# A change to a kernel

A Trainium2 kernel in raw Bass. Each change is traced through the code before it is run; then its result is given, and at the end why.

## The inputs

From the reference program:

~~~python
D_MODEL = 1024
BATCH = 1
SEQ = 1024
DEPTH = 1
CHUNK = 64
D_MIX = D_MODEL
W_GROUP = D_MIX // 4
GMLP_GROUPS = 4
GMLP_DG = W_GROUP // GMLP_GROUPS
GMLP_CHUNK = 128
DSA_HEADS = 4
DSA_HEAD_DIM = W_GROUP // DSA_HEADS
IDX_HEADS = 8
IDX_DIM = 32
DSA_TOPK = 256
DSA_QBLK = 128
POOL_GROUPS = 4
POOL_DG = W_GROUP // POOL_GROUPS
POOL_WINDOWS = (2, 4, 8, 16)
SWA_HEADS = 4
SWA_KV_HEADS = 2
SWA_HEAD_DIM = W_GROUP // SWA_HEADS
SWA_WINDOW = 128
REL_BUCKETS = 32
REL_MAX_DIST = 1024
D_FF = 2816
CONV_WIDTH = 3
EPS = 1e-6
NEG_INF = -1e30
IN_WIDTHS = (2 * W_GROUP,
             W_GROUP, W_GROUP, W_GROUP,
             IDX_HEADS * IDX_DIM, IDX_DIM, IDX_HEADS,
             W_GROUP,
             W_GROUP,
             SWA_KV_HEADS * SWA_HEAD_DIM,
             SWA_KV_HEADS * SWA_HEAD_DIM)
N_IN = (2 * W_GROUP + 3 * W_GROUP + IDX_HEADS * IDX_DIM + IDX_DIM + IDX_HEADS
        + W_GROUP + W_GROUP + 2 * SWA_KV_HEADS * SWA_HEAD_DIM)
def setup_inputs(seed: int = 0) -> dict:
    key = jax.random.key(seed)
    ks = jax.random.split(key, 20)
    def nrm(k, shape, s):
        return jax.random.normal(k, shape, jnp.float32) * s
    return {
        "x": nrm(ks[0], (BATCH, SEQ, D_MODEL), 1.0),
        "c": nrm(ks[1], (BATCH, D_MODEL), 1.0),
        "w_ada": nrm(ks[2], (DEPTH, D_MODEL, 6 * D_MODEL), 0.5 * D_MODEL ** -0.5),
        "b_ada": nrm(ks[3], (DEPTH, 6 * D_MODEL), 0.01),
        "norm1_g": 1.0 + nrm(ks[4], (DEPTH, D_MODEL), 0.02),
        "norm2_g": 1.0 + nrm(ks[5], (DEPTH, D_MODEL), 0.02),
        "w_in": nrm(ks[6], (DEPTH, D_MODEL, N_IN), D_MODEL ** -0.5),
        "gmlp_ws": nrm(ks[7], (DEPTH, GMLP_GROUPS, GMLP_CHUNK, GMLP_CHUNK), GMLP_CHUNK ** -0.5),
        "gmlp_bs": 1.0 + nrm(ks[8], (DEPTH, GMLP_GROUPS, GMLP_CHUNK), 0.02),
        "pool_w": nrm(ks[9], (DEPTH, POOL_GROUPS, POOL_DG, POOL_DG), POOL_DG ** -0.5),
        "pool_scale": 0.5 + nrm(ks[10], (DEPTH, W_GROUP), 0.1),
        "swa_sinks": nrm(ks[11], (DEPTH, SWA_HEADS), 0.5),
        "rel_bias": nrm(ks[12], (REL_BUCKETS, DSA_HEADS + SWA_HEADS), 0.5),
        "mix_out_g": 1.0 + nrm(ks[13], (DEPTH, D_MIX), 0.02),
        "w_out": nrm(ks[14], (DEPTH, D_MIX, D_MODEL), D_MIX ** -0.5),
        "ffn_w_up": nrm(ks[15], (DEPTH, D_MODEL, 2 * D_FF), D_MODEL ** -0.5),
        "ffn_conv_w": nrm(ks[16], (DEPTH, CONV_WIDTH, D_FF), CONV_WIDTH ** -0.5),
        "ffn_conv_b": nrm(ks[17], (DEPTH, D_FF), 0.01),
        "ffn_w_down": nrm(ks[18], (DEPTH, D_FF, D_MODEL), D_FF ** -0.5),
        "final_g": 1.0 + nrm(ks[19], (D_MODEL,), 0.02),
    }
def setup_inputs(seed=0):
    import zlib
    import numpy as np
    out = dict(_drawn_inputs(seed))
    spreads = {}
    factors = {'b_ada': 3.544,
     'norm1_g': 5.956,
     'norm2_g': 8.0,
     'gmlp_bs': 8.0,
     'swa_sinks': 8.0,
     'mix_out_g': 8.0,
     'ffn_conv_b': 8.0,
     'final_g': 2.83}
    for name, (base, spread) in spreads.items():
        noise = np.random.default_rng([zlib.crc32(name.encode()), seed]).standard_normal(out[name].shape)
        drawn = base * np.exp(spread * noise) if base else spread * noise
        out[name] = __import__('jax').numpy.asarray(drawn.astype(out[name].dtype))
    for name, factor in factors.items():
        out[name] = (out[name] * factor).astype(out[name].dtype)
    return out
~~~

## The kernel

This version passes the check below. Parts that the changes do not touch are left out, as marked.

~~~python
from contextlib import ExitStack
import numpy as np
import concourse.bass as bass
from concourse import mybir
F32 = mybir.dt.float32
F32R = mybir.dt.float32r
ALU = mybir.AluOpType
ACT = mybir.ActivationFunctionType
AX = mybir.AxisListType.X
P = 128
D = 1024
S = 1024
KD = D // P
NBLK = S // P
HALF = 512
HB = HALF // P
# ... lines 17 to 29 left out
U_QI, U_KIWI, U_Q, U_K, U_V, U_C, U_DQ, U_DK, U_DV, U_A = 0, 2, 3, 5, 7, 9, 11, 13, 14, 15
N_IN = 19
# ... lines 32 to 34 left out
N_UNITS = N_IN + N_HALF
WI_COL = 32
TOP_BLOCKS = range(2, NBLK)
LATE_BLOCKS = range(HB, NBLK)
# ... lines 39 to 48 left out
def build(nc, a, out):
    with ExitStack() as ctx:
# ... lines 51 to 54 left out
        RA, RB, RC, RD, RE, RG, RH = 0, 65536, 98304, 131072, 155648, 163840, 180736
# ... lines 56 to 93 left out
        cond = at("cond", [P, D], RB + 28672)
# ... lines 95 to 107 left out
        w_ada0 = at("w_ada0", [P, 2, 2, D], RD)
# ... lines 109 to 113 left out
        diag_y = at("diag_y", [P, 4, HB, P], RE)
# ... lines 115 to 130 left out
        ident = small("ident", [P, P])
# ... lines 132 to 143 left out
        ada = small("ada", [P, 48])
# ... lines 145 to 161 left out
        ps = ctx.enter_context(nc.psum_tensor("ps", [P, 8, 512], F32))
# ... lines 163 to 168 left out
        def backwards(ap):
            *dims, (step, n) = ap.ap
            return bass.AP(tensor=ap.tensor, offset=ap.offset + step * (n - 1), ap=[*dims, [-step, n]])
# ... lines 172 to 180 left out
        ada_summed = sem("ada_summed")
# ... lines 182 to 222 left out
        v_out = sem("v_out")
# ... lines 224 to 275 left out
        def link(eng, s, ins):
            chain[s.name] = chain.get(s.name, 0) + 1
            ins.then_inc(s, 1)
            eng.wait_ge(s, chain[s.name])
        def half_base(h):
            return N_IN + N_HALF * h
# ... lines 282 to 288 left out
        N_SEQ = N_IN + 2 * N_HALF
        N_FIRST = 4
        DOT_UNIT = 5
# ... lines 292 to 296 left out
        Y_BANKS = (0, 1, 6, 7)
        ADA_UNIT = 3
        EARLY = [b for b in TOP_BLOCKS if b not in LATE_BLOCKS]
        TOP_STEPS = N_IN - DOT_UNIT
        early_steps = {step: 2 if step < DOT_STEPS else 4 if step < DOT_STEPS + 2 else 3
                       for step in range(1, TOP_STEPS)}
        assert sum(early_steps.values()) == ROUNDS
        N1 = KD
        def w_of(n):
            at_ = {0: 0, 1: 1, N_FIRST: 2}.get(n)
# ... lines 307 to 309 left out
        def bank_of(n):
            return 2 * (n if n < N_FIRST else n % 2)
        def turned_through(I):
            return sum(-(-(J // HEADS + 1) // 4) for J in range(I + 1))
        def q_place(b):
            return 2 * (b // HB) + b % 2
# ... lines 316 to 325 left out
        def _(sp):
            sp.dma_start(cond[:], a["c"].partition_broadcast(P)).then_inc(c_loaded, 16)
# ... lines 328 to 330 left out
            for name, dst in (("b_ada", b_ada), ("norm_g", norm_g), ("ident", ident)):
                sp.dma_start(dst[:], a[name]).then_inc(first_params_loaded, 16)
            w = a["w"].rearrange("u p k c -> u p (k c)")
            def load(n):
                if n >= 2:
                    sp.wait_ge(w_lo_ready, n - 1)
                sp.dma_start(w_raw[:, n % 2], w[n]).then_inc(w_loaded[n % 2], 16)
            wa = a["w_ada"].rearrange("(c p) d -> p c d", p=P)
            def load_ada(i):
                if i >= 2:
                    sp.wait_ge(ada_summed, 2 * (i - 1))
                for j in range(2):
                    sp.dma_start(w_ada0[:, i % 2, j], wa[:, KD * j + i]).then_inc(ada_w_first[i], 16)
            load_ada(0)
            load_ada(1)
            load(0)
            load(1)
            sp.dma_start(rel[:], a["rel_bias"]).then_inc(rel_loaded, 16)
            sp.dma_start(onehot[:], a["onehot"]).then_inc(rel_loaded, 16)
            for name, dst in (("mix_g", mix_g), ("fin_g", fin_g), ("conv_w", conv_w), ("gm_b", gm_b),
                              ("ws_t", ws_t), ("pool_c", pool_c)):
                sp.dma_start(dst[:], a[name]).then_inc(params_loaded, 16)
            sp.dma_start(sinks[:], a["sinks"].partition_broadcast(P)).then_inc(params_loaded, 16)
            sp.dma_start(pool_s[:], a["pool_s"].partition_broadcast(P)).then_inc(params_loaded, 16)
            load_ada(2)
            load(2)
            load_ada(3)
            load(3)
            for i in range(4, KD):
                load_ada(i)
            load(4)
            load(5)
            sp.wait_ge(unit_done, 2)
            for n in range(ADA_UNIT, N_IN):
                if N_FIRST <= n < N_IN - 2:
                    load(n + 2)
                for c in (16 + 2 * (n - ADA_UNIT), 17 + 2 * (n - ADA_UNIT)):
                    if c >= 18:
                        sp.wait_ge(ada_rest_summed, c - 17)
                    sp.dma_start(w_ada1[:, c % 2], wa[:, c]).then_inc(ada_w_rest[c % 2], 16)
            load(N_IN)
            load(N_IN + 1)
            sp.wait_ge(ada_rest_summed, 32)
            sp.wait_ge(bias_row_stored, 16)
            sp.dma_start(swa_bias[:], bass.AP(tensor=f_dram, offset=HEADS * (S + P), ap=[[1, P], [S + P, HEADS], [1, 2 * P]])).then_inc(swa_table_loaded, 16)
            sp.dma_start(pool_w[:], a["pool_w"]).then_inc(pool_w_loaded, 16)
            sp.wait_ge(unit_done, N_IN)
            for b in range(2):
                load_queries(sp, b)
            for h in range(2):
                nb = half_base(h)
                with sp.Fori(1 - h, N_HALF // 2, 1) as i:
                    for j in range(2):
                        sp.wait_ge(w_lo_ready, nb + j - 1 + 2 * i)
                        sp.dma_start(w_raw[:, (nb + j) % 2], w[N_IN + j + 2 * i]
                                     ).then_inc(w_loaded[(nb + j) % 2], 16)
            for n in range(N_SEQ, N_SEQ + 2):
                sp.wait_ge(w_lo_ready, n - 1)
                sp.dma_start(w_raw[:, n % 2], w[0]).then_inc(w_loaded[n % 2], 16)
        @block.gpsimd
        def _(pool):
            def w_lo_unit(slot, ready, i=None):
                pool.wait_ge(w_hi_ready, ready)
                pool.tensor_tensor(r(w_lo[:, slot]), w_raw[:, slot], w_hi[:, slot],
                                   ALU.subtract).then_inc(w_lo_ready, 1)
            def lo(n):
                hi_t, lo_t = w_of(n)
# ... lines 398 to 401 left out
            def doubled(src, win, dst, row):
                plink(pool.tensor_tensor(dst[row:P, 2 * win - 1:], src[row:P, 2 * win - 1:],
                                         src[row:P, win - 1:16 + S - win], ALU.add))
            def pool_out(tile, row, sums, win):
                rows = slice(row, row + 64)
                plink(pool.tensor_tensor(sums[rows, 16:32], sums[rows, 16:32], pool_c[rows, tile], ALU.mult))
                plink(pool.tensor_scalar(sums[rows, 32:], sums[rows, 32:], 1.0 / win, None, ALU.mult))
# ... lines 409 to 412 left out
            for n in range(N_FIRST):
# ... lines 414 to 416 left out
            pool.wait_ge(w_lo_ready, N_FIRST)
            pool.memset(ws_t[64:128, :, 0:64], 0.0).then_inc(consts_set, 1)
            pool.wait_ge(consts_set, 4)
            lo(N_FIRST)
            def ada_products(n):
                for c in (16 + 2 * (n - ADA_UNIT), 17 + 2 * (n - ADA_UNIT)):
                    pool.wait_ge(ada_w_rest[c % 2], 16 * (n - ADA_UNIT + 1))
                    t = w_ada1[:, c % 2]
                    pool.tensor_tensor(t, t, cond[:], ALU.mult).then_inc(ada_weighted, 1)
# ... lines 426 to 430 left out
            ada_products(ADA_UNIT)
            query_key_lo(U_Q)
            for n in range(N_FIRST, N_IN):
# ... lines 434 to 464 left out
            pool.wait_ge(unit_done, N_IN)
            sink_column(0)
            sink_column(1)
            lo(N_IN + 1)
# ... lines 469 to 471 left out
            def masked_bias(I):
# ... lines 473 to 475 left out
                pool.tensor_tensor(bias_m[:, I % 2, 0:P * (b + 1)],
                                   backwards((bias_1 if b >= HB else bias_0)[:, hd, 0:P * (b + 1)]),
                                   score[:, SC[b]:SC[b] + P * (b + 1)], ALU.add).then_inc(bias_and_mask, 1)
            for b in range(NBLK):
# ... lines 480 to 485 left out
                pool.tensor_tensor(gm_sq[:, b % 2], vn[:, b], vn[:, b], ALU.mult).then_inc(ln_centred, 1)
# ... lines 487 to 489 left out
            for h in range(2):
# ... lines 491 to 497 left out
                for I in range(HEADS * max(2, HB * h) + 2 * h, HEADS * HB * (h + 1)):
                    masked_bias(I)
                pairs(nb, N_OUT // 2)
                for g, nf, nu, nd, f0 in group_bases(h):
# ... lines 502 to 509 left out
                    if h == 0 and g == 2:
                        tables_ready(1)
                        for I in range(HEADS * HB, HEADS * HB + 2):
# ... lines 513 to 515 left out
        def _(act):
            def split_hi(slot, ready_sem, ready, used):
# ... lines 518 to 520 left out
                act.activation(r(w_hi[:, slot]), w_raw[:, slot], ACT.Copy).then_inc(w_hi_ready, 1)
            def hi(n):
                rs, rv = raw_ready(n)
                act.wait_ge(rs, rv)
                if n > N_FIRST:
                    act.wait_ge(unit_done, n - 1)
                act.activation(r(w_of(n)[0]), w_raw[:, n % 2], ACT.Copy).then_inc(w_hi_ready, 1)
            def hi_in(n, i, step=2):
                rs, rv = raw_ready(n)
                split_hi(n % 2, rs, rv + 8 * step * i, n - 1 + step * i)
            act.wait_ge(c_loaded, 16)
            act.activation(cond[:], cond[:], ACT.Silu).then_inc(cond_ready, 1)
            for n in range(KD):
                act.wait_ge(x_loaded[n // 2], 16)
                if n >= 2:
                    act.wait_ge(squares_added, n - 1)
                act.activation(sq_x[:, n % 2], x_sb[:, n], ACT.Square, scale=D ** -0.5).then_inc(squares_ready, 1)
            def root(m, bank, blocks=HB):
                act.wait_ge(mean_square, m + 1)
                act.activation(root_s[:, 0:blocks], ps[:, bank, 0:blocks], ACT.Sqrt, bias=eps[:]).then_inc(root_ready, 1)
            root(0, 4, NBLK)
            hi(0)
# ... lines 543 to 554 stand in the diff
                    act.activation(r(hi_t(g)), tmp[:, g % 2], ACT.Identity, bias=bias(g)).then_inc(norm_hi, 1)
            def h_tile(g):
                act.wait_ge(norm_scaled, g + 1)
                act.activation(r(h_hi[:, g]), h_t[:, g % 2], ACT.Identity, bias=mod[:, g:g + 1]).then_inc(norm_hi, 1)
            h_tile(0)
            hi(3)
            for g in range(1, KD):
                h_tile(g)
            act.wait_ge(bias_row_stored, 16)
            hi(N_FIRST)
            def relus(quad):
                for i in range(4 * quad, 4 * quad + 4):
                    n = DOTS[i][2]
                    act.wait_ge(dots_done, i + 1)
                    act.activation(ps[:, 4 + i % 4, 0:n], ps[:, 4 + i % 4, 0:n], ACT.Relu,
                                   scale=IDX_DIM ** -0.5).then_inc(relu_ready, 1)
                b = DOTS[i][0]
                if b + 2 < NBLK and DOTS[i + 1][0] != b:
                    stack_queries(b + 2)
            def v_evac(g):
# ... lines 575 to 581 stand in the diff
                                  qi_dram.ap()[part].rearrange("h d s -> d h s")[:, :, P * b:P * b + P]
                                  ).then_inc(qi_loaded[b % 2], 16)
            def evac(n):
                act.wait_ge(unit_done, n + 1)
                src = ps[:, bank_of(n):bank_of(n) + 2].rearrange("p b c -> p (b c)")
                f = ACT.Copy
                if n == U_KIWI:
                    for j in range(2):
                        act.activation(r(ki_st[IDX_DIM * j:IDX_DIM * j + IDX_DIM]), src[0:IDX_DIM], ACT.Copy)
                    dst = kiwi[:]
                elif n < U_KIWI:
                    dst = r(qi_hi[:, n])
                elif n < U_V:
                    if n > U_Q:
                        act.wait_ge(qk_lo_ready, n - U_Q)
                    dst = qk_f[:]
                elif n < U_C:
                    dst = stage[n - U_V][:]
                elif n < U_DQ:
                    dst = zc[n - U_C][:, 16:]
                elif n < U_DK:
                    dst = dq[:, n - U_DQ]
                elif n == U_DK:
                    dst = dk[:]
                elif n == U_DV:
                    dst = stage[2][:]
                else:
                    dst, f = za_t[:, n - U_A], ACT.Gelu_apprx_tanh
                act.activation(dst, src, f).then_inc(unit_out, 1)
                if U_Q <= n < U_V:
                    act.wait_ge(unit_out, n + 1)
                    if n > U_Q:
                        act.wait_ge(qk_stored, 32 * (n - U_Q))
                    act.activation(r(qk_hi[:]), qk_f[:], ACT.Copy).then_inc(qk_hi_ready, 1)
            def ada_sums(n):
                for c in (16 + 2 * (n - ADA_UNIT), 17 + 2 * (n - ADA_UNIT)):
                    act.wait_ge(ada_weighted, c - 15)
                    t = w_ada1[:, c % 2]
                    act.activation(t, t, ACT.Copy, accum_out=ada[:, c:c + 1]).then_inc(ada_rest_summed, 1)
            def store_index_queries(n):
                act.wait_ge(unit_out, n + 1)
                act.wait_ge(qi_lo_ready, n + 1)
                for part, t in enumerate((qi_hi, qi_lo)):
                    act.dma_start(qi_dram.ap()[part, 4 * n:4 * n + 4].rearrange("h d s -> (h d) s"),
                                  t[:, n]).then_inc(qi_stored, 16)
            evac(0)
            evac(1)
            store_index_queries(0)
            evac(U_KIWI)
            store_index_queries(1)
            evac(U_Q)
            hi(N_FIRST + 1)
# ... lines 634 to 640 stand in the diff
                step = n - DOT_UNIT
                if 0 <= step < DOT_STEPS:
                    relus(2 * step)
                if U_Q < n <= U_V:
                    act.wait_ge(qk_lo_ready, n - U_Q)
                    for part, t in enumerate((qk_hi, qk_lo)):
                        act.dma_start(qk_dram.ap()[part, 2 * (n - 1 - U_Q):2 * (n - U_Q)].rearrange("h d s -> (h d) s"),
                                      t[:]).then_inc(qk_stored, 16)
                if n == U_V + 1:
                    act.wait_ge(qk_stored, 128)
# ... lines 651 to 666 stand in the diff
            hi(N_IN + 1)
            act.dma_start(bias_0[:], bias_rows).then_inc(table_loaded, 16)
            for b in range(NBLK):
                c0 = P if b == 0 else 0
                act.wait_ge(swa_max, b + 1)
                lg = logit[:, b % 2]
                for h in range(HEADS):
                    act.activation(lg[:, h, c0:], lg[:, h, c0:], ACT.Exp, bias=sm_neg[:, b % 3, h:h + 1],
                                   accum_out=sm_sum[:, b % 3, h:h + 1]).then_inc(swa_exp, 1)
                for j in range(2):
                    act.wait_ge(swa_turned, 2 * b + j + 1)
                    if b >= 2 and j == 0:
                        act.wait_ge(swa_product, b - 1)
                    src = ps[:, 6 if j == 0 else 1].rearrange("p (h c) -> p h c", h=4)
                    if c0:
                        act.activation(p_t[:, b % 2, 4 * j + 1:4 * j + 4:2], src[:, 1::2], ACT.Copy).then_inc(swa_probs, 1)
                    else:
                        act.activation(p_t[:, b % 2, 4 * j:4 * j + 4], src, ACT.Copy).then_inc(swa_probs, 1)
            act.wait_ge(ln_var_ready, NBLK)
            act.activation(st2[:, 0:32], st[:, 0:32], ACT.Sqrt, bias=eps[:], scale=1.0 / 64).then_inc(ln_root_ready, 1)
            n_pt = [0]
            for h in range(2):
                nb = half_base(h)
                def exps(i):
                    b = HB * h + i // 2
                    for e in range(2):
# ... lines 693 to 696 left out
                        act.activation(lg, lg, ACT.Exp, bias=sm_neg[:, b % 2, hd:hd + 1],
                                       accum_out=sm_sum[:, b % 2, hd:hd + 1]).then_inc(dsa_exp, 1)
                def probs_back(i):
                    b = HB * h + i // 2
                    for e in range(2):
                        I = HEADS * b + 2 * (i % 2) + e
                        for t in range(0, b + 1, 4):
# ... lines 704 to 707 left out
                            act.activation(p_t[:, I % 2, t:t + m],
                                           ps[:, 6 if n_pt[0] % 2 == 0 else 1].rearrange("p (h c) -> p h c", h=4)[:, 0:m],
                                           ACT.Copy).then_inc(dsa_probs, 1)
                            n_pt[0] += 1
                def y_squares(b):
# ... lines 713 to 719 left out
                    for m in range(4):
                        at_ = 4 * (b % HB) + m
                        act.activation(junk[:, m], y[:, b, W * m:W * m + W], ACT.Square,
                                       accum_out=st[:, at_:at_ + 1]).then_inc(y_squares_ready, 1)
# ... lines 724 to 731 left out
                for i in range(2 * HB):
                    probs_back(i)
                    if i in (0, 2):
                        b = HB * h + i // 2
# ... lines 736 to 739 left out
                    if i % 2 == 0 and i > 0:
                        y_squares(HB * h + i // 2 - 1)
                    if i + 1 < 2 * HB:
                        exps(i + 1)
                y_squares(HB * h + HB - 1)
# ... lines 745 to 751 left out
                for g in range(KD):
                    act.wait_ge(y_turned, KD * h + g + 1)
                    act.activation(r(y_hi[:, g]), ps[:, Y_BANKS[g % 4]], ACT.Copy, scale=mix_g[:, g:g + 1]).then_inc(norm_hi, 1)
# ... lines 755 to 772 left out
                for g, nf, nu, nd, f0 in group_bases(h):
                    F = 2 + NF * h + f0
                    with act.Fori(0, nf // 2, 1) as i:
                        for u in range(2):
# ... lines 777 to 779 left out
                            act.activation(conv_in[:, u, 0:2], halo[:, f0 + u + 2 * i], ACT.Copy).then_inc(halo_in, 1)
# ... lines 781 to 783 left out
                            act.activation(conv_in[:, u, 2:], ps[:, u], ACT.Copy)
                            act.activation(halo[:, f0 + u + 2 * i], ps[:, u, HALF - 2:], ACT.Copy).then_inc(conv_in_ready, 1)
# ... lines 786 to 788 left out
                            act.wait_ge(act_ready, f + 1)
                            act.activation(r(act_hi[:, u + 2 * i]), act_f[:, u], ACT.Copy).then_inc(act_hi_ready, 1)
                    if h == 0 and g == 2:
                        for b in range(HB, HB + 2):
                            load_queries(act, b)
                    column_loop(nd, J + 8 + 8 * g, s0 if g == 2 else 0)
            root(4, FIN_BANK)
            results(1)
            act.wait_ge(out_stored, 16 * 2 * KD)
        @block.vector
        def _(dve):
            def vlink(ins):
                link(dve, dve_chain, ins)
            def add_squares(n0, count, ring, acc):
                for n in range(n0, n0 + count):
                    dve.wait_ge(squares_ready, n + 1)
                    dve.tensor_tensor(acc, acc, ring[:, n % 2], ALU.add).then_inc(squares_added, 1)
                    dve.wait_ge(squares_added, n + 1)
            def root(m, diag, blocks=HB):
                dve.wait_ge(root_ready, m + 1)
                vlink(dve.reciprocal(root_r[:, 0:blocks], root_s[:, 0:blocks]))
                dve.tensor_tensor(diag.rearrange("p (t c) -> p t c", c=P),
# ... lines 811 to 822 stand in the diff
                vlink(dve.scalar_tensor_tensor(out=scale_g[:, 0, i:i + 1], in0=ada[:, KD + i:KD + i + 1],
                                               scalar=b_scale[:, i:i + 1], in1=norm_g[:, 0, i:i + 1],
                                               op0=ALU.add, op1=ALU.mult))
            def scaled(i):
                if i >= 2:
                    dve.wait_ge(norm_lo, i - 1)
                    dve.wait_ge(norm_hi, i - 1)
                dve.scalar_tensor_tensor(out=h_t[:, i % 2], in0=x_sb[:, i], scalar=scale_g[:, 0, i:i + 1], in1=rms_x[:],
                                         op0=ALU.mult, op1=ALU.mult).then_inc(norm_scaled, 1)
            def rest(i):
                dve.wait_ge(norm_hi, i + 1)
                dve.scalar_tensor_tensor(out=r(h_lo[:, i]), in0=h_t[:, i % 2], scalar=mod[:, i:i + 1], in1=h_hi[:, i],
                                         op0=ALU.add, op1=ALU.subtract).then_inc(norm_lo, 1)
            vlink(dve.memset(sum_x[:], 0.0))
            add_squares(0, KD, sq_x, sum_x[:])
# ... lines 838 to 856 stand in the diff
                    dve.wait_ge(norm_lo, n0)
                make(0).then_inc(norm_scaled, 1)
                for g in range(count):
                    if g + 1 < count:
                        if g >= 1:
                            dve.wait_ge(norm_lo, n0 + g)
                        make(g + 1).then_inc(norm_scaled, 1)
                    dve.wait_ge(norm_hi, n0 + g + 1)
                    lo_, hi_ = lo_t(g)
                    dve.scalar_tensor_tensor(out=r(lo_), in0=tmp[:, g % 2], scalar=shift(g), in1=hi_,
                                             op0=ALU.add, op1=ALU.subtract).then_inc(norm_lo, 1)
            for n in range(2):
                dve.wait_ge(unit_out, n + 1)
                dve.tensor_tensor(r(qi_lo[:, n]), ps[:, 2 * n:2 * n + 2].rearrange("p b c -> p (b c)"), qi_hi[:, n],
                                  ALU.subtract).then_inc(qi_lo_ready, 1)
            dve.wait_ge(unit_out, U_KIWI + 1)
            dve.tensor_tensor(r(ki_st[2 * IDX_DIM:]), ps[0:IDX_DIM, bank_of(U_KIWI):bank_of(U_KIWI) + 2].rearrange("p b c -> p (b c)"),
                              ki_st[0:IDX_DIM], ALU.subtract).then_inc(ki_lo_ready, 1)
            dve.wait_ge(wi_turned, 1)
            dve.tensor_scalar(wis[:], ps[:, 6, 0:48].rearrange("p (b h) -> p b h", b=6), IDX_HEADS ** -0.5, None,
                              ALU.mult).then_inc(wi_scaled, 1)
            dve.wait_ge(wi_scaled, 1)
            def accumulate(quad):
                for i in range(4 * quad, 4 * quad + 4):
                    b, k0, n, h = DOTS[i]
                    dst = score[:, SC[b] + k0:SC[b] + k0 + n]
                    wgt = wis[:, b - 2, h:h + 1]
                    dve.wait_ge(relu_ready, i + 1)
                    if h == 0:
                        dve.tensor_scalar(dst, ps[:, 4 + i % 4, 0:n], wgt, None, ALU.mult).then_inc(scores_added, 1)
                    else:
                        dve.wait_ge(scores_added, i)
                        dve.scalar_tensor_tensor(out=dst, in0=ps[:, 4 + i % 4, 0:n], scalar=wgt, in1=dst,
                                                 op0=ALU.mult, op1=ALU.add).then_inc(scores_added, 1)
# ... lines 891 to 909 left out
            def mask_of(b):
                vlink(dve.tensor_scalar(sc_of(b), sc_of(b), TAKEN_BELOW, NEG, ALU.is_gt, ALU.mult))
            taken = 0
            for step in range(TOP_STEPS):
                if step < DOT_STEPS:
                    accumulate(2 * step)
                    accumulate(2 * step + 1)
                if step in early_steps:
                    with dve.Fori(0, early_steps[step], 1) as i:
                        top_round(EARLY, len(EARLY) * (taken + i))
                    taken += early_steps[step]
# ... lines 921 to 925 left out
            vlink(dve.tensor_tensor(mod[:, 16:48], ada[:, 16:48], b_ada[:, 16:48], ALU.add))
            vlink(dve.tensor_scalar(scale_g[:, 1], mod[:, 4 * KD:5 * KD], 1.0, None, ALU.add))
            dve.tensor_tensor(scale_g[:, 1], scale_g[:, 1], norm_g[:, 1], ALU.mult).then_inc(mod_ready, 1)
            def by_group(ap):
                return ap.rearrange("p (g c) -> p g c", c=64)
            def ln_mean(b):
# ... lines 932 to 934 left out
                dve.tensor_scalar(mean, mean, 1.0 / 64, None, ALU.mult).then_inc(ln_mean_ready, 1)
# ... lines 936 to 942 left out
            def swa_softmax(b):
                c0 = P if b == 0 else 0
                lg = logit[:, b % 2]
                src = ps[:, 4 - 2 * (b % 2):6 - 2 * (b % 2)].rearrange("p a (h c) -> p (a h) c", h=2)
# ... lines 947 to 949 left out
                vlink(dve.scalar_tensor_tensor(out=lg[:, :, c0:2 * P], in0=src[:, :, c0:], scalar=HD ** -0.5,
                                               in1=backwards(swa_bias[:, :, 0:2 * P - c0]), op0=ALU.mult, op1=ALU.add))
                dve.wait_ge(sink_ready, b + 1)
                vlink(dve.tensor_reduce(sm_max[:, b % 3], lg[:, :, c0:], AX, ALU.max))
                dve.tensor_scalar(sm_neg[:, b % 3], sm_max[:, b % 3], -1.0, None, ALU.mult).then_inc(swa_max, 1)
            def swa_out(b):
# ... lines 956 to 958 left out
                dve.tensor_tensor(y[:, b, 3 * W:].rearrange("p (h c) -> p h c", h=HEADS),
                                  ps[:, 7 if b % 2 == 0 else 0, 0:W].rearrange("p (h c) -> p h c", h=HEADS),
                                  sm_rec[:, b % 3].unsqueeze(2).to_broadcast([P, HEADS, HD]),
                                  ALU.mult).then_inc(swa_out_ready, 1)
# ... lines 963 to 965 left out
            for q4 in range(4):
                ins = dve.tensor_tensor(y[:, 2 * q4:2 * q4 + 2, 2 * W:3 * W],
                                        ps[:, POOL_BANKS[q4]].rearrange("p (b c) -> p b c", b=2),
                                        pool_s[:].unsqueeze(1).to_broadcast([P, 2, W]), ALU.mult)
# ... lines 970 to 979 left out
            def gmlp_outputs():
# ... lines 981 to 983 left out
                dve.tensor_tensor(vg, vg, st3[:, 0:32].unsqueeze(2).to_broadcast([P, 4 * NBLK, 64]),
                                  ALU.mult).then_inc(vn_ready, 1)
                for g in range(4):
                    cols = slice(64 * g, 64 * g + 64)
                    dve.wait_ge(gate_done, g + 1)
                    dve.scalar_tensor_tensor(out=y[:, :, cols],
                                             in0=ps[:, GATE_BANKS[g]].rearrange("p (b c) -> p b c", b=NBLK),
                                             scalar=gm_b[:, g:g + 1], in1=gm[:, :, cols],
                                             op0=ALU.add, op1=ALU.mult).then_inc(gmlp_out, 1)
# ... lines 993 to 995 left out
            for h in range(2):
# ... lines 997 to 1002 left out
                def soft(i):
                    b = HB * h + i // 2
                    n = P * (b + 1)
                    for e in range(2):
# ... lines 1007 to 1016 left out
                        dve.scalar_tensor_tensor(out=logit4[:, I % 4, 0:n],
                                                 in0=ps[:, 2 + 2 * e:4 + 2 * e].rearrange("p a c -> p (a c)")[:, 0:n],
                                                 scalar=HD ** -0.5, in1=bias,
                                                 op0=ALU.mult, op1=ALU.add).then_inc(dsa_biased, 1)
                    for e in range(2):
# ... lines 1022 to 1025 left out
                        dve.tensor_scalar(sm_neg[:, b % 2, hd:hd + 1], sm_max[:, b % 2, hd:hd + 1], -1.0, None,
                                          ALU.mult).then_inc(dsa_max, 1)
                def final_norm(hh):
                    for g in range(KD):
                        dve.scalar_tensor_tensor(out=fin_o[:, g], in0=x2[:, g], scalar=fin_g[:, g:g + 1],
                                                 in1=ps[:, FIN_BANK], op0=ALU.mult, op1=ALU.mult).then_inc(final_ready, 1)
# ... lines 1032 to 1040 left out
                for i in range(2 * HB):
                    if i + 2 < 2 * HB:
                        soft(i + 2)
                    if i % 2 == 1:
                        b = HB * h + i // 2
# ... lines 1046 to 1048 left out
                        dve.tensor_tensor(y[:, b, W:2 * W].rearrange("p (h c) -> p h c", h=HEADS),
                                          ps[:, 7 if b % 2 == 0 else 0, 0:W].rearrange("p (h c) -> p h c", h=HEADS),
                                          sm_rec[:, b % 2].unsqueeze(2).to_broadcast([P, HEADS, HD]),
                                          ALU.mult).then_inc(dsa_out_ready, 1)
                dve.wait_ge(y_root_ready, h + 1)
                vlink(dve.reciprocal(st3[:, 0:16], st2[:, 0:16]))
                for m_ in range(4):
                    dve.tensor_tensor(diag_y[:, m_], ident[:].unsqueeze(1).to_broadcast([P, HB, P]),
                                      st3[:, 0:16].rearrange("p (t m) -> p m t", m=4)[:, m_].unsqueeze(2)
                                      .to_broadcast([P, HB, P]), ALU.mult).then_inc(y_diag_ready, 1)
                n0, s0 = N1 + 16 * h, 2 * KD + 16 * h
                for g in range(KD):
                    dve.wait_ge(norm_hi, n0 + g + 1)
                    dve.scalar_tensor_tensor(out=r(y_lo[:, g]), in0=ps[:, Y_BANKS[g % 4]], scalar=mix_g[:, g:g + 1],
                                             in1=y_hi[:, g], op0=ALU.mult, op1=ALU.subtract).then_inc(norm_lo, 1)
                def column_loop(base, gate, q0, beside=lambda i: None, i0=0, i1=KD // 2, sums=True):
                    if q0 and sums:
                        vlink(dve.memset(sum2[:], 0.0))
                    with dve.Fori(i0, i1, 1) as i:
                        for j in range(2):
                            dve.wait_ge(unit_done, base + j + 1 + 2 * i)
                            o = x2[:, j + 2 * i]
                            dve.scalar_tensor_tensor(out=o, in0=ps[:, 2 + j], scalar=mod[:, bass.ds(gate + j + 2 * i, 1)],
                                                     in1=o, op0=ALU.mult, op1=ALU.add).then_inc(residual_added, 1)
# ... lines 1073 to 1076 left out
                        beside(i)
# ... lines 1078 to 1086 left out
                split_tiles(N1 + KD * h, n0 + KD, KD,
                            lambda g: dve.scalar_tensor_tensor(out=h2_t[:, g % 2], in0=x2[:, g],
                                                               scalar=scale_g[:, 1, g:g + 1], in1=ps[:, 6],
                                                               op0=ALU.mult, op1=ALU.mult),
                            h2_t, lambda g: (h2_lo[:, g], h2_hi[:, g]),
                            lambda g: mod[:, 3 * KD + g:3 * KD + g + 1])
                for g, nf, nu, nd, f0 in group_bases(h):
                    F = 2 + NF * h + f0
                    with dve.Fori(0, nf // 2, 1) as i:
                        for u in range(2):
# ... lines 1097 to 1099 left out
                            dve.scalar_tensor_tensor(out=conv_t[:, u], in0=conv_in[:, u, 1:HALF + 1],
                                                     scalar=conv_w[:, f0 + u + 2 * i, 1:2], in1=conv_t[:, u],
                                                     op0=ALU.mult, op1=ALU.add).then_inc(conv_tap_added, 1)
                            dve.wait_ge(conv_tap_added, f + 1)
                            dve.scalar_tensor_tensor(out=conv_t[:, u], in0=conv_in[:, u, 0:HALF],
                                                     scalar=conv_w[:, f0 + u + 2 * i, 0:1], in1=conv_t[:, u],
                                                     op0=ALU.mult, op1=ALU.add).then_inc(conv_done, 1)
# ... lines 1107 to 1112 left out
                            dve.tensor_tensor(act_f[:, u], conv_t[:, u], ps[:, 4 + u], ALU.mult).then_inc(act_ready, 1)
# ... lines 1114 to 1118 left out
                    beside = lambda i: top_round(LATE_BLOCKS, R0 + m * rounds[0] + m * i)
                    if h == 0 and g < 2:
                        column_loop(nd, 5 * KD, q0, beside)
# ... lines 1122 to 1136 left out
        def _(pe):
# ... lines 1138 to 1140 left out
            def over_features(m, count, bank, sums, diag, blocks=HB):
# ... lines 1142 to 1146 left out
                for i in range(blocks // HB):
# ... lines 1148 to 1156 left out
            def first_units():
                for kk in range(KD):
                    pe.wait_ge(norm_lo, kk + 1)
                    for n in range(N_FIRST):
                        if kk == 0:
                            pe.wait_ge(w_lo_ready, n + 1)
                        hi_t, lo_t = w_of(n)
                        for bank, xh, xl in in_parts(n):
                            pe.matmul(ps[:, bank], r(hi_t[:, kk]), r(xh(kk)), start=(kk == 0), stop=False)
                            pe.matmul(ps[:, bank], r(hi_t[:, kk]), r(xl(kk)), start=False, stop=False)
                        for bank, xh, xl in in_parts(n):
                            mm = pe.matmul(ps[:, bank], r(lo_t[:, kk]), r(xh(kk)), start=False, stop=(kk == KD - 1))
                        if kk == KD - 1:
                            mm.then_inc(unit_done, 1)
            def gemm(slot, nk, parts, ready, *waits, tiles=None, beside=None, first=None):
# ... lines 1172 to 1175 left out
                for kk in range(nk):
                    last_k = kk == nk - 1
                    if tiles:
                        pe.wait_ge(*tiles(kk))
                    for bank, xh, xl in parts:
                        pe.matmul(ps[:, bank], r(hi_t[:, kk]), r(xh(kk)), start=(kk == 0), stop=False)
                        pe.matmul(ps[:, bank], r(hi_t[:, kk]), r(xl(kk)), start=False, stop=False)
                    for bank, xh, xl in parts:
                        mm = pe.matmul(ps[:, bank], r(lo_t[:, kk]), r(xh(kk)), start=False, stop=last_k)
                    if beside and not last_k:
                        beside(kk)
                mm.then_inc(unit_done, 1)
            def in_parts(n):
                return [(bank_of(n) + i,
                         lambda kk, i=i: h_hi[:, kk, HALF * i:HALF * i + HALF],
                         lambda kk, i=i: h_lo[:, kk, HALF * i:HALF * i + HALF]) for i in range(2)]
            def dots(quad):
                if quad == 0:
                    pe.wait_ge(wi_scaled, 1)
                    pe.wait_ge(ki_lo_ready, 1)
                b = DOTS[4 * quad][0]
                pe.wait_ge(qi_loaded[b % 2], 48 * (b // 2))
                for i in range(4 * quad, 4 * quad + 4):
                    b, k0, n, h = DOTS[i]
                    if i >= 4:
                        pe.wait_ge(scores_added, i - 3)
# ... lines 1202 to 1212 stand in the diff
                if n == DOT_UNIT:
                    pe.wait_ge(unit_out, N_FIRST)
                    for b in TOP_BLOCKS:
                        mm = pe.matmul(ps[:, 6, 8 * (b - 2):8 * (b - 2) + 8], kiwi[:, P * b:P * b + P],
                                       ident[:, WI_COL:WI_COL + IDX_HEADS], start=True, stop=True)
                    mm.then_inc(wi_turned, 1)
# ... lines 1219 to 1225 stand in the diff
                    pe.wait_ge(unit_out, U_V + 2)
                    for g in range(4):
                        v_turn(g, stage[g // 2])
                if n == U_A + 1:
                    pe.wait_ge(unit_out, U_DV + 1)
                    for g in range(4, 6):
                        v_turn(g, stage[2])
            pe.wait_ge(unit_out, N_IN)
            for b in range(NBLK):
                if b >= 2:
                    pe.wait_ge(gm_out, b - 1)
                for t in range(4):
                    tr = pe.transpose(ps[:, 4 + b % 2, P * t:P * t + P], za_t[:, t, P * b:P * b + P], ident[:])
                tr.then_inc(gm_turned, 1)
            pe.wait_ge(v_out, 6)
            pe.wait_ge(gm_out, NBLK)
            pe.wait_ge(mod_ready, 1)
            def swa_logits(b):
                c0 = P if b == 0 else 0
                if b >= 2:
                    pe.wait_ge(swa_max, b - 1)
                bank = 4 - 2 * (b % 2)
# ... lines 1248 to 1274 left out
            for b in range(NBLK):
# ... lines 1276 to 1281 left out
                for j in range(2):
# ... lines 1283 to 1286 left out
                    for hh in range(2):
                        for c in ([1] if b == 0 else [0, 1]):
                            at_ = P * (2 * hh + c)
                            tr = pe.transpose(ps[:, 6 if j == 0 else 1, at_:at_ + P],
                                              lg[:, 2 * j + hh, P * c:P * c + P], ident[:])
                    tr.then_inc(swa_turned, 1)
# ... lines 1293 to 1305 left out
            for h in range(2):
                def logits(i):
                    b, t = HB * h + i // 2, i % 2
# ... lines 1309 to 1331 left out
                for i in range(2 * HB):
                    b = HB * h + i // 2
                    turned = []
                    for e in range(2):
                        I = HEADS * b + 2 * (i % 2) + e
                        pe.wait_ge(dsa_exp, I + 1)
                        for t0 in range(0, b + 1, 4):
                            if n_pt[0] >= 2:
                                pe.wait_ge(dsa_probs, n_pt[0] - 1)
                            for t in range(t0, min(t0 + 4, b + 1)):
                                tr = pe.transpose(ps[:, 6 if n_pt[0] % 2 == 0 else 1, P * (t - t0):P * (t - t0) + P],
                                                  logit4[:, I % 4, P * t:P * t + P], ident[:])
                            tr.then_inc(dsa_turned, 1)
                            n_pt[0] += 1
                        turned.append(n_pt[0])
                    if i + 2 < 2 * HB:
                        logits(i + 2)
                    for e in range(2):
# ... lines 1350 to 1354 left out
                        if hd == 0 and b == HB + 1:
# ... lines 1356 to 1360 left out
                pe.wait_ge(dsa_out_ready, HB * (h + 1))
                n0, s0 = N1 + 16 * h, 2 * KD + 16 * h
                for g in range(KD):
# ... lines 1364 to 1366 left out
                    for t in range(4):
                        tr = pe.matmul(ps[:, Y_BANKS[g % 4], P * t:P * t + P], y[:, HB * h + t, P * g:P * g + P],
                                       diag_y[:, g // 2, t], start=True, stop=True)
                    tr.then_inc(y_turned, 1)
# ... lines 1371 to 1377 left out
                column_loop(nb, J, KD, lambda kk: y_hi[:, kk], lambda kk: y_lo[:, kk],
                            tiles=lambda kk: (norm_lo, n0 + kk + 1))
                over_features(1 + 2 * h, s0, 6, sum2, diag2)
                for g, nf, nu, nd, f0 in group_bases(h):
                    F = 2 + NF * h + f0
                    with pe.Fori(0, nf // 2, 1) as i:
                        for u in range(2):
                            f = F + u + 2 * i
                            for j, bank, signal in ((0, u, conv_in_ready), (1, 4 + u, act_ready)):
                                gemm((nu + j) % 2, KD, [(bank, lambda kk: h2_hi[:, kk], lambda kk: h2_lo[:, kk])],
                                     nu + j + 1 + 2 * u + 4 * i, (signal, f - 1),
                                     tiles=(lambda kk: (norm_lo, n0 + KD + kk + 1)) if (g, u, j) == (0, 0, 0) else None)
                    J += KD
                    column_loop(nd, J, nf, lambda kk: act_hi[:, kk], lambda kk: act_lo[:, kk],
                                tiles=lambda kk: (act_lo_ready, F + kk + 1))
# ... lines 1393 to 1438 left out
def kernel(x, c, w_ada, b_ada, norm1_g, norm2_g, w_in, gmlp_ws, gmlp_bs, pool_w, pool_scale,
# ... lines 1440 to 1445 left out
    arrays = {
# ... lines 1447 to 1454 left out
        "ident": np.eye(P, dtype=np.float32),
# ... lines 1456 to 1473 left out
~~~

## The check

Each version is built for the chip and then run in the instruction-level simulator with its race detector on. The run must end, and the outputs must be finite and agree with the reference within bounds. A version can fail by a data race, a semaphore race, a deadlock, NaN or inf, wrong values, a read of memory that it has not written, or a refusal by the build. The simulator fills memory that was never written with NaN and refuses most reads of bytes that still belong to an earlier tile.

## Change 1, to the kernel above

~~~diff
--- before.py
+++ after.py
@@ -362,14 +362,12 @@
             load(5)
             sp.wait_ge(unit_done, 2)
             for n in range(ADA_UNIT, N_IN):
-                if N_FIRST <= n < N_IN - 2:
+                if n >= N_FIRST:
                     load(n + 2)
                 for c in (16 + 2 * (n - ADA_UNIT), 17 + 2 * (n - ADA_UNIT)):
                     if c >= 18:
                         sp.wait_ge(ada_rest_summed, c - 17)
                     sp.dma_start(w_ada1[:, c % 2], wa[:, c]).then_inc(ada_w_rest[c % 2], 16)
-            load(N_IN)
-            load(N_IN + 1)
             sp.wait_ge(ada_rest_summed, 32)
             sp.wait_ge(bias_row_stored, 16)
             sp.dma_start(swa_bias[:], bass.AP(tensor=f_dram, offset=HEADS * (S + P), ap=[[1, P], [S + P, HEADS], [1, 2 * P]])).then_inc(swa_table_loaded, 16)
@@ -543,12 +541,12 @@
             hi(1)
             act.wait_ge(rms_spread, 1)
             act.activation(rms_x[:], ps[:, 4:6].rearrange("p b c -> p (b c)"), ACT.Copy).then_inc(rms_kept, 1)
-            hi(2)
             act.wait_ge(bias_row_made, 1)
             act.activation(fbias[:].rearrange("p (a b) -> p a b", a=3), ps[0:8, 0:3, 0:384],
                            ACT.Copy).then_inc(bias_row_out, 1)
             act.wait_ge(bias_row_out, 1)
             act.dma_start(f_dram.ap(), fbias[:]).then_inc(bias_row_stored, 16)
+            hi(2)
             def split_tiles(t0, n0, count, tmp, hi_t, bias):
                 for g in range(count):
                     act.wait_ge(norm_scaled, t0 + g + 1)
@@ -575,7 +573,7 @@
                 act.wait_ge(v_turned, g + 1)
                 col, blk = g // 2, HB * (g % 2)
                 dst = v[:, blk:blk + HB, P * col:P * col + P] if col < 2 else dv[:, blk:blk + HB]
-                act.activation(dst, ps[:, 6].rearrange("p (b c) -> p b c", b=HB), ACT.Copy).then_inc(v_out, 1)
+                act.activation(dst, ps[:, 4 + g % 4].rearrange("p (b c) -> p b c", b=HB), ACT.Copy).then_inc(v_out, 1)
             def stack_queries(b):
                 for j, part in enumerate((0, 1, 0)):
                     act.dma_start(qi_st[IDX_DIM * j:IDX_DIM * j + IDX_DIM, b % 2],
@@ -634,7 +632,6 @@
             act.wait_ge(qi_stored, 64)
             for b in TOP_BLOCKS[:2]:
                 stack_queries(b)
-            ada_sums(ADA_UNIT)
             for n in range(N_FIRST, N_IN):
                 if n > N_FIRST:
                     hi(n + 1)
@@ -651,16 +648,17 @@
                     for part in range(2):
                         act.dma_start(k_st[HD * part:HD * part + HD],
                                       qk_dram.ap()[part, HEADS:].rearrange("h d s -> d h s")).then_inc(k_loaded, 16)
+                ada_sums(n - 1)
                 evac(n)
                 if 0 <= step < DOT_STEPS:
                     relus(2 * step + 1)
-                ada_sums(n)
                 if n == U_A:
                     for g in range(4):
                         v_evac(g)
                 if n == U_A + 1:
                     for g in range(4, 6):
                         v_evac(g)
+            ada_sums(N_IN - 1)
             for b in range(NBLK):
                 act.wait_ge(gm_turned, b + 1)
                 act.activation(gm[:, b], ps[:, 4 + b % 2], ACT.Copy).then_inc(gm_out, 1)
@@ -811,12 +809,11 @@
                                   ident[:].unsqueeze(1).to_broadcast([P, blocks, P]),
                                   root_r[:, 0:blocks].unsqueeze(2).to_broadcast([P, blocks, P]),
                                   ALU.mult).then_inc(diag_ready, 1)
-            def ada_tiles(i):
+            def ada_tile(i, j):
                 dve.wait_ge(ada_w_first[i], 32)
-                for j in range(2):
-                    t, c = w_ada0[:, i % 2, j], KD * j + i
-                    dve.scalar_tensor_tensor(out=t, in0=t, scalar=1.0, in1=cond[:], op0=ALU.mult, op1=ALU.mult,
-                                             accum_out=ada[:, c:c + 1]).then_inc(ada_summed, 1)
+                t, c = w_ada0[:, i % 2, j], KD * j + i
+                dve.scalar_tensor_tensor(out=t, in0=t, scalar=1.0, in1=cond[:], op0=ALU.mult, op1=ALU.mult,
+                                         accum_out=ada[:, c:c + 1]).then_inc(ada_summed, 1)
             def shift_scale(i):
                 dve.wait_ge(ada_summed, 2 * i + 2)
                 dve.tensor_tensor(mod[:, i:i + 1], ada[:, i:i + 1], b_ada[:, i:i + 1], ALU.add)
@@ -838,19 +835,23 @@
             dve.wait_ge(first_params_loaded, 16 * 3)
             vlink(dve.tensor_scalar(b_scale[:], b_ada[:, KD:2 * KD], 1.0, None, ALU.add))
             dve.wait_ge(cond_ready, 1)
+            ada_tile(0, 0)
+            ada_tile(0, 1)
             root(0, diag_x[:], NBLK)
-            ada_tiles(0)
-            ada_tiles(1)
+            ada_tile(1, 0)
+            ada_tile(1, 1)
             shift_scale(0)
             dve.wait_ge(rms_kept, 1)
             scaled(0)
             for i in range(KD):
                 if i + 2 < KD:
-                    ada_tiles(i + 2)
+                    ada_tile(i + 2, 0)
+                rest(i)
+                if i + 2 < KD:
+                    ada_tile(i + 2, 1)
                 if i + 1 < KD:
                     shift_scale(i + 1)
                     scaled(i + 1)
-                rest(i)
             dve.wait_ge(params_loaded, 16 * 8)
             def split_tiles(t0, n0, count, make, tmp, lo_t, shift):
                 if n0:
@@ -1202,11 +1203,11 @@
                     pe.matmul(ps[:, 4 + i % 4, 0:n], r(qi_st[:, b % 2, h]), r(ki_st[:, k0:k0 + n]),
                               start=True, stop=True).then_inc(dots_done, 1)
             def v_turn(g, src):
-                if g > 0:
-                    pe.wait_ge(v_out, g)
+                if g >= 4:
+                    pe.wait_ge(v_out, g - 3)
                 for t in range(HB):
                     blk = HB * (g % 2) + t
-                    tr = pe.transpose(ps[:, 6, P * t:P * t + P], src[:, P * blk:P * blk + P], ident[:])
+                    tr = pe.transpose(ps[:, 4 + g % 4, P * t:P * t + P], src[:, P * blk:P * blk + P], ident[:])
                 tr.then_inc(v_turned, 1)
             first_units()
             for n in range(N_FIRST, N_IN):
@@ -1219,7 +1220,7 @@
                 step = n - DOT_UNIT
                 gemm(n % 2, KD, in_parts(n), n + 1, (unit_out, n - 3 if n < N_FIRST + 2 else n - 1),
                      *([(qi_lo_ready, n - 3)] if n < N_FIRST + 2 else []),
-                     beside=(lambda kk: {2: lambda: dots(2 * step), 6: lambda: dots(2 * step + 1)}.get(kk, int)())
+                     beside=(lambda kk: {5 if step == 0 else 2: lambda: dots(2 * step), 6: lambda: dots(2 * step + 1)}.get(kk, int)())
                      if 0 <= step < DOT_STEPS else None, first=w_of(n))
                 if n == U_A:
                     pe.wait_ge(scores_added, len(DOTS))
~~~

### Trace

1. The hunks, in order.
- SP: `load(N_IN)` and `load(N_IN + 1)` move into the loop at n = 17, 18; `w_raw`, `w_lo_ready`, `w_loaded`.
- ACT: `hi(2)` moves behind the `fbias` copy and store; `w_hi_ready`, PSUM banks 0 to 2.
- ACT `v_evac`: source bank 6 becomes `4 + g % 4`; `v_out`.
- ACT: `ada_sums` shifts from after `evac(n)` to `ada_sums(n - 1)` before it, with `ada_sums(N_IN - 1)` after the loop; `ada_weighted`, `ada_rest_summed`, `w_ada1`.
- DVE: `ada_tiles` splits into `ada_tile(i, j)`; `rest(i)` moves ahead of `shift_scale(i + 1)` and `scaled(i + 1)`; `ada_summed`, `norm_lo`, `h_t`.
- PE `v_turn`: bank `4 + g % 4`, wait `v_out >= g - 3` for g >= 4 only.
- PE: at step 0 `dots(0)` runs at kk = 5 instead of 2.

2. SP loads. `load(n)` waits `w_lo_ready >= n - 1`. At n = 17, `load(19)` needs 18, which is lo(17); at n = 18, `load(20)` needs 19, which is lo(18). Each now stands before the `w_ada1` DMAs of its trip: c = 44, 45 and c = 46, 47. Does lo(17) or lo(18) depend on those DMAs? Pool's loop body is left out (lines 434 to 464). The printed lines put `lo(N_FIRST)` before the loop, `ada_products(ADA_UNIT)` after it, and `lo(N_IN + 1)` after the loop. lo(18) needs ACT's hi(18), issued at the top of trip 17. By then ACT has run only ada_sums up to 15 (c up to 41), whose DMAs precede `load(19)`. No cycle passes through ACT. A cycle on Pool would need ada_products(17) before lo(17); the printed start has lo(4) ahead of ada_products(3). Trips 4 to 16 already have this shape: `load(18)` waits for lo(16) before c = 42, 43. The number and slot order of the loads are unchanged, so the `w_loaded` values hold.

3. `ada_sums` on ACT. The calls still run 3, 4, ..., 18: sixteen calls, 32 increments, matching `sp.wait_ge(ada_rest_summed, 32)`. Can the later sum close a cycle through SP? Trip m of SP waits `ada_rest_summed >= c - 17`, the sums of unit m - 1, issued in ACT trip m. ACT trip m begins with hi(m + 1), needing load(m + 1), which SP issues in trip m - 1 ahead of that trip's waits. Numbers: ACT trip 4 runs ada_sums(3), c = 16, 17, waiting `ada_weighted` 1, 2; SP sent c = 16, 17 after `unit_done >= 2` with no further wait. ACT trip 5 runs hi(6); load(6) sits at the head of SP trip 4. Then ada_sums(4) needs c = 18, 19, whose DMAs wait for sums 1, 2 from trip 4. ACT trip 18 runs hi(19), loaded in SP trip 17 after its trip 16 waits for the sums of unit 15 from ACT trip 16. The final ada_sums(18) needs c = 46, 47, behind load(20), which needs lo(18); their DMAs also need the sums of unit 17 from trip 18. All are met. ada_sums(n - 1) now precedes the same `evac(n)` that it preceded before, one position later. Slot reuse of `w_ada1[:, c % 2]` stays guarded by `ada_rest_summed >= c - 17`. DVE's wait before `mod[:, 16:48]` is in lines 921 to 925, left out.

4. `hi(2)` after the bias row. ACT now waits `bias_row_made >= 1` before hi(2). Does the bias row need hi(2)? Its producer is left out. The copy reads `ps[0:8, 0:3, 0:384]`, banks that `first_units` writes for units 0 and 1, so the row is made before those units; first_units needs `norm_lo`, which follows `h_tile` after both items in either order. The `w_hi_ready` order stays 0, 1, 2, 3. Which wait shields banks 0 to 2? Unit 0 waits `norm_lo >= 1`, from rest(0), which waits `norm_hi >= 1`, from h_tile(0), issued after `act.wait_ge(bias_row_out, 1)`. The copy is complete by then.

5. DVE order. `ada_summed` still counts (0,0), (0,1), (1,0), (1,1), (2,0), ...: pair i ends at 2i + 2, as `shift_scale` and `load_ada` expect. ada_tile(0, 0) before `root` needs `ada_w_first[0] >= 32` and `cond_ready`, both waited for. In trip 0: ada_tile(2, 0) waits load_ada(2), which waits `ada_summed >= 2`, and precedes load(2) on SP. rest(0) waits `norm_hi >= 1`; h_tile(0) needs scaled(0), already issued, and hi(2), needing load(2), needing lo(0). Trip 1: ada_tile(3, 0) sits behind load(2); rest(1) needs h_tile(1), behind hi(3) and load(3), which follows load_ada(3) with `ada_summed >= 4`, reached before the loop, and lo(1). Trip 2: load_ada(4) waits 6, given in trip 0. Trip 5: load_ada(7) waits 12, given in trip 3. No cycle. Is `h_t` reused safely? scaled(2) waits `norm_lo >= 1` and `norm_hi >= 1` before writing slot 0. Does rest(i) read `mod[:, i]` in time? The `mod` add is followed by the `vlink`ed instruction and its wait, then by scaled(i) and the `norm_hi` wait. rest(0) reads `h_t[:, 0]` only after `norm_hi >= 1`, which implies `norm_scaled >= 1`. ada_tile(i + 2, 1) repeats an already met wait; its slot `w_ada0[:, i % 2, 1]` is covered by the 32.

6. `v_turn` banks. g = 0 to 3 write banks 4, 5, 6, 7 at n == U_A = 15. Each transpose is 128 fp32 columns, four fill 512, one bank. Are banks 4, 5, 7 free? `gemm` for n >= 4 uses `bank_of(n)` = 0 or 2, banks 0 to 3. Units 2 and 3 used banks 4 to 7; `evac(U_KIWI)` and `evac(U_Q)` were done since `unit_out >= 14` for gemm 15. Dots also use `4 + i % 4`; `pe.wait_ge(scores_added, len(DOTS))` stands before the turns, and each score add followed its relu. g = 4 writes bank 4 after `v_out >= 1`, g = 5 bank 5 after `v_out >= 2`: the readers of exactly those banks. ACT reads bank `4 + g % 4` after `v_turned >= g + 1` while PE writes a different bank. The Trainium skill, "PSUM — Partial Sum Buffer", states that different banks run clean and that matmuls complete in program order, so the increment on the last transpose covers the four.

7. Later users of banks 4 and 5. The gm transposes write `ps[:, 4 + b % 2]` for b = 0, 1 with no `gm_out` wait. Before the change those banks were not read by `v_evac`. Are v_evac(4) and v_evac(5) finished? PE waits `unit_out >= 19`, incremented by evac(18)'s activation, while `v_out` is first waited to 6 only after the gm loop. On ACT, v_evac(4), (5) are issued in trip 16, before trips 17 and 18. The order is therefore by ACT's queue alone: no wait on `v_out` lies between them. The Trainium skill, "PSUM — Partial Sum Buffer", states that ScalarE's queue is strict FIFO and that an engine-attached increment fires on completion. Between v_evac(5) and evac(18) stand hi(18), ada_sums(16), evac(17), hi(19), ada_sums(17), and evac(18) itself waits `unit_done >= 19`. The bank reads belong to instructions ahead in that FIFO, so `unit_out >= 19` closes it. Banks 6 and 7 are next used after `v_out >= 6`.

8. `dots(0)` at kk = 5. It still precedes dots(1) at kk = 6, so `dots_done` keeps its order; kk = 5 is not the last k, so `beside` fires. dots(1) waits `scores_added >= 1` to 4, needing relus(0), issued in ACT trip 5 before evac(5). Its own waits are untouched.

9. Weighing. Counts agree on every semaphore and no cycle shows in the printed lines. The riskiest new access is the gm transpose into banks 4 and 5 after v_evac(4), (5), closed by `pe.wait_ge(unit_out, N_IN)` through ACT's FIFO order; a race report there is the main residual risk, a cycle through Pool's unprinted loop the second. The version should pass.

Verdict before the run: it passes the check (chance of passing: 77 in 100).

### Result

The version passed the check.

## Why change 1 passed

A near version deadlocked:

~~~text
DeadlockException: Deadlock detected!
simulate(): machine quiescent with 55 timeline(s) still parked — deadlock:
  core 0 I-1531: parked on SemWait { wait: SyncWait { sync_type: semaphore, id: 141, ant_name: Some("w_loaded_1"), wait_mode: sem_ge_imm, wait_value: Some(160), wait_reg: None }, receive_overhead_ns: 4 }
  core 0 I-293: parked on SemWait { wait: SyncWait { sync_type: semaphore, id: 122, ant_name: Some("ada_rest_summed"), wait_mode: sem_ge_imm, wait_value: Some(29), wait_reg: None }, receive_overhead_ns: 0 }
[cut]
~~~

From that version to this one:

~~~diff
--- before.py
+++ after.py
@@ -363,5 +363,5 @@
             sp.wait_ge(unit_done, 2)
             for n in range(ADA_UNIT, N_IN):
-                if N_FIRST <= n < N_IN - 2:
+                if n >= N_FIRST:
                     load(n + 2)
                 for c in (16 + 2 * (n - ADA_UNIT), 17 + 2 * (n - ADA_UNIT)):
@@ -369,6 +369,4 @@
                         sp.wait_ge(ada_rest_summed, c - 17)
                     sp.dma_start(w_ada1[:, c % 2], wa[:, c]).then_inc(ada_w_rest[c % 2], 16)
-            load(N_IN)
-            load(N_IN + 1)
             sp.wait_ge(ada_rest_summed, 32)
             sp.wait_ge(bias_row_stored, 16)
~~~

The tightest place was the pairing of `ada_sums(n - 1)` on ACT with SP's last loads. ACT's trip 18 issues `hi(19)` before `ada_sums(17)`.

In the near version `load(N_IN)` stood after SP's loop. SP's last trip waits `ada_rest_summed >= c - 17` = 29 for c = 46, the first sum of unit 17. `hi(19)` needs load(19), the tenth load into slot 1 (1, 3, ..., 19), so 10 × 16 = 160. The message shows both waits: I-293 on `ada_rest_summed` 29 and I-1531 on `w_loaded_1` 160. They are likely SP and ACT; no engine is named.

The rule comes from the code: each queue blocks at its waits in issue order, so a load that a waiter needs must be issued before any wait on that waiter's later work. `if n >= N_FIRST: load(n + 2)` issues load(19) at the head of trip 17, behind `ada_rest_summed` waits up to 26 only, which ACT's trip 16 meets.

In the kernel above the loads also follow the loop. There `ada_sums(17)` ran in trip 17, ahead of `hi(19)`. The near version on a chip is not run; the cycle would likely hang there too.

The trace in hindsight. Step 3 decided it: hi(19) "loaded in SP trip 17", the link the near version lacks. In step 3 "trip 16 waits for the sums of unit 15 from ACT trip 16" holds, but "one position later" is false: `ada_sums(n - 1)` now directly precedes `evac(n)`, behind `hi(n + 1)` and `relus(2 * step)`, and that move behind `hi` is the risk. In step 7 the list "hi(18), ada_sums(16), evac(17), hi(19), ada_sums(17)" is right, yet it is queue order only; the pass shows no race report there and settles nothing about the chip. Steps 2, 3 and 4 rested on left-out lines; the pass settles the Pool-cycle doubt. Step 9 ranked the bank reuse above the load order.

To carry over. When a semaphore-raising step moves behind a wait on its own engine (here `ada_sums` behind `hi(n + 1)`), run the last loop trips by hand. Check that the DMA behind that wait is issued before the DMA queue waits for the moved increment.
